# A change to a kernel

A Trainium2 kernel in raw Bass. Each change is traced through the code before it is run; then its result is given, and at the end why.

## The inputs

From the reference program:

~~~python
D_MODEL = 1024
BATCH = 1
SEQ = 256
DEPTH = 1
NSA_HEADS = 8
NSA_KV_GROUPS = 2
NSA_HEAD_DIM = 64
NSA_WIDTH = NSA_HEADS * NSA_HEAD_DIM
NSA_KV_WIDTH = NSA_KV_GROUPS * NSA_HEAD_DIM
CMP_LEN = 32
CMP_STRIDE = 16
CMP_HIDDEN = 256
SEL_BLOCK = 64
SEL_TOPN = 16
WINDOW = 512
Q_BLOCK = 128
ROPE_THETA = 500000.0
ROPE_DIM = NSA_HEAD_DIM // 4
RET_HEADS = 4
RET_QK_DIM = 128
RET_V_DIM = 256
RET_QK_WIDTH = RET_HEADS * RET_QK_DIM
RET_V_WIDTH = RET_HEADS * RET_V_DIM
RET_CHUNK = 128
RET_ROPE_BASE = 10000.0
RMS_EPS = 1e-6
GN_EPS = 1e-6
PROJ_SIZES = (
    NSA_WIDTH,
    NSA_KV_WIDTH,
    NSA_KV_WIDTH,
    NSA_KV_WIDTH,
    NSA_KV_WIDTH,
    NSA_KV_WIDTH,
    NSA_KV_WIDTH,
    NSA_HEADS * 3,
    NSA_WIDTH,
    RET_QK_WIDTH,
    RET_QK_WIDTH,
    RET_V_WIDTH,
    RET_V_WIDTH,
    D_MODEL,
    D_MODEL,
)
PROJ_TOTAL = sum(PROJ_SIZES)
N_MEM = 256
SSD_EXPAND = 2
D_INNER = SSD_EXPAND * D_MODEL
SSD_HEAD_DIM = 64
SSD_HEADS = D_INNER // SSD_HEAD_DIM
def setup_inputs(seed=0):
    out = dict(first_inputs(seed))
    for name, value in second_inputs(seed + 1).items():
        if name != "x":
            out[name + "_2"] = value
    return out
def setup_inputs(seed=0):
    import zlib
    import numpy as np
    out = dict(_drawn_inputs(seed))
    spreads = {}
    factors = {'b_nsa_gate': 3.271,
     'cmp_pe_k': 8.0,
     'cmp_pe_v': 6.053,
     'norm_mix_2': 2.699,
     'conv_b_2': 3.283,
     'ssd_norm_2': 3.26,
     'q_a_norm_2': 8.0,
     'kv_a_norm_2': 6.017,
     'norm_xattn_2': 8.0,
     'norm_mem_2': 8.0,
     'b_router_group_2': 29.56,
     'b_router_expert_2': 34.92,
     'norm_final_2': 7.885,
     'd_skip_2': 3.025,
     'norm_moe_2': 8.0}
    for name, (base, spread) in spreads.items():
        noise = np.random.default_rng([zlib.crc32(name.encode()), seed]).standard_normal(out[name].shape)
        drawn = base * np.exp(spread * noise) if base else spread * noise
        out[name] = jnp.asarray(drawn.astype(out[name].dtype))
    for name, factor in factors.items():
        out[name] = (out[name] * factor).astype(out[name].dtype)
    return out
~~~

## The kernel

This version passes the check below. Parts that the changes do not touch are left out, as marked.

~~~python
import numpy as np
import concourse.bass as bass
from concourse import mybir
from contextlib import ExitStack
P, TT, S, DM = 128, 2, 256, 1024
UW = 2048
NRAW, NSPL = 3, 3
NSHARE = 21
EPS = 1e-6
TWO_PI = 6.283185307179586
PI_PARTS = (6.28125, 1.93500518798828125e-3, 3.019916050561733e-7)
NEXP = 32
# ... lines 13 to 23 left out
for _n, _w in (("ident", 128), ("tri", 128), ("stri", 128), ("ones", 128), ("cmpmask", 30), ("cos", 16), ("sin", 16),
# ... lines 25 to 32 left out
def unit_plan():
    plan = []
    def add(name, src, rows, cols, nk=4):
        for i, k0 in enumerate(range(0, rows // P, nk)):
            plan.append((name, i, src, k0 * P, min(nk, rows // P - k0), cols))
    def add_pair(name, src):
        for i in range(2):
            for half in range(2):
                plan.append((f"{name}{half}", i, src, 512 * i, 4, r(512 * half, 512 * half + 512)))
# ... lines 42 to 99 left out
def bank_plan(units):
    G, W, O, ends = [], [], [], {}
# ... lines 102 to 150 left out
    G += [("m", j) for j in range(4)]
    gemm("rt", [("rt", 0)])
    W += [("kT", 0), ("Sc", 0), ("Tc", 0)]
    W += [("S", 0)]
    for u in range(16):
        W += [("S", u + 1)] * (u < 15) + [("T", u)]
    O += [("Oc", 0), ("Oc", 1)] + [("O", q) for q in range(4)]
    for h in range(4):
        W += [("QK", h), ("A", h)]
        O += [("R", h)]
    W += [("ya1", 0), ("ya1", 1)]
    ends[("ya1", 1)] = max(i for i, u in enumerate(units) if u[0] == "ya1")
    W += [("mem", j) for j in range(3)] + [("xk0", 0), ("xk0", 1)]
    ends[("xk0", 1)] = max(i for i, u in enumerate(units) if u[0] == "xk0")
    O += [("mem", 3)]
    W += [("qa", 0), ("qa", 1), ("ck", 0), ("kp", 0), ("mQ", 0), ("mS", 0)]
    for u in range(16):
        if u % 2 == 0 and u < 14:
            W += [("mQ", u // 2 + 1)]
# ... lines 170 to 176 stand in the diff
        O += [("Y", i)]
    W += [("ys1", 0), ("ys1", 1)]
    ends[("ys1", 1)] = max(i for i, u in enumerate(units) if u[0] == "ys1")
    W += [("xS", 0), ("xT", 0), ("xS", 1), ("xT", 1), ("xS", 2), ("xS", 3), ("xT", 2), ("xT", 3)]
    O += [("xO", h) for h in range(4)]
    W += [("rtt", 0), ("ds", 0), ("cn", 0), ("od", 0), ("pT", 0), ("ws", 0)]
    jobs = {}
    counts = [0] * 8
    for pool, banks in ((G, (0, 1, 2, 3)), (W, (4, 5, 6)), (O, (7,))):
        for i, j in enumerate(pool):
            b = banks[i % len(banks)]
            full = None if j in ends else counts[b]
            counts[b] += j not in ends
            jobs[j] = (b, i // len(banks), full, ends.get(j), i)
    total = [sum(1 for j in jobs.values() if j[0] == b) for b in range(8)]
    return jobs, total
def program(nc, x_d, mem_d, pos_d, cst_d, sml_d, dec_d, npost_d, nfin_d, w_d, ew_d, out_d):
# ... lines 194 to 208 left out
    with ctx:
        base = 16512
        def at(name, off, shape, dt=f32):
            n = 4 if dt != bf16 else 2
            size = n * int(np.prod(shape[1:]))
            assert off + size <= 229344, (name, off + size)
            return nc.alloc_sbuf_tensor_at(name, shape, dt, offset=off)
        KB = 1024
# ... lines 217 to 225 left out
        identb = at("identb", o, [P, P], bf16); o += 256
        negb = at("negb", o, [P, P], bf16); o += 256
# ... lines 228 to 234 left out
        C = lambda n: sub(CONST, cst, n)
        D = lambda n: sub(SMALL, sml, n)
        ident, tri, stri, ones = C("ident"), C("tri"), C("stri"), C("ones")
# ... lines 238 to 273 left out
        hg = at("hg", a + 2 * KB, [P, 4, 120])
        a += 4 * KB
        pT = at("pT", a, [P, 2, 512])
        cs = at("cs", a + 2 * KB, [P, 16, 15])
        a += 4 * KB
        tmp = at("tmp", a, [P, 2, 512])
        vcb = at("vcb", a + 2 * KB, [P, 2, 4, 64])
        kcT = at("kcT", a + 1920, [P, 32])
        a += 4 * KB
        a = A
        pa = at("pa", a, [P, TT, 416])
        pb = at("pb", a + 3328, [P, TT, 288])
        gmT = at("gmT", a, [P, 8, S])
        a += 8 * KB
        qm = at("qm", a, [P, TT, 1536])
        a += 12 * KB
        vm = at("vm", a, [P, TT, DM])
        ymT = at("ymT", a, [P, 8, S])
# ... lines 292 to 298 stand in the diff
        b0 = a
        km = at("km", a, [P, 16, S])
        a += 16 * KB
        qmT = at("qmT", a, [P, 2, 512])
        a += 4 * KB
        pr2 = at("pr2", a, [P, 2, 384])
        a += 3 * KB
        pT2 = at("pT2", a, [P, 2, 384])
        a += 3 * KB
        cv = at("cv", a, [P, 2, 2, S])
        a += 4 * KB
        dts = at("dts", a, [P, 8, 64])
        a += 2 * KB
        zt = at("zt", A, [P, TT, 2048])
        btok = at("btok", A + 16 * KB, [P, 512])
        st = at("st", A + 18 * KB, [P, 512])
        xtok = at("xtok", b0, [P, TT, 2048])
        segM = at("segM", b0 + 16 * KB, [P, 2, 512])
        cbm = at("cbm", b0 + 20 * KB, [P, 2, 512])
        xd = at("xd", b0 + 24 * KB, [P, 512])
        carried = at("carried", b0 + 32 * KB, [P, 512])
        yt = at("yt", b0 + 26 * KB, [P, 2, 512])
        m2hi = at("m2hi", b0, [P, 8, S], f32r)
        m2lo = at("m2lo", b0 + 8 * KB, [P, 8, S], f32r)
        kx = at("kx", A + 8 * KB, [P, 8, S])
        vx = at("vx", A + 16 * KB, [P, TT, DM])
        qx = at("qx", A + 24 * KB, [P, 8, S])
        px = at("px", A + 32 * KB, [P, 2, 512])
        pxT = at("pxT", A + 36 * KB, [P, 2, 512])
        a = [A + 8 * KB]
        def small(name, shape, dt=f32):
            size = ((2 if dt == bf16 else 4) * int(np.prod(shape[1:])) + 31) // 32 * 32
            t = at(name, a[0], shape, dt)
            a[0] += size
# ... lines 333 to 364 left out
        negid = negb
# ... lines 366 to 382 left out
        def sem(name):
            if name not in sems:
                sems[name] = ctx.enter_context(nc.semaphore(name))
            return sems[name]
# ... lines 387 to 391 left out
        def pj(job):
            return ps[JOBS[job][0]]
        def wait_full(eng, job):
            b, _, full, end, _ = JOBS[job]
            if end is not None:
                eng.wait_ge(weights_used, end + 1)
            else:
                eng.wait_ge(bank_full[b], full + 1)
        def wait_done(eng, job):
            b, k = JOBS[job][:2]
            eng.wait_ge(bank_done[b], k + 1)
        def release(ins, job):
            ins.then_inc(bank_done[JOBS[job][0]], 1)
# ... lines 405 to 408 left out
        def _(sp):
# ... lines 410 to 431 left out
            for n, (j, part, u) in enumerate(RING):
# ... lines 433 to 447 left out
                if part == 0:
                    sp.wait_ge(sem("over_ready"), 1)
                    which = sp.value_load(overi[0:1, 0, k:k + 1], min_val=0, max_val=NEXP - 1)
                    more = sp.value_load(overi[0:1, 1, k:k + 1], min_val=0, max_val=1)
                    further[k] = (which, more)
                which, more = further[k]
                sp.dma_start(dst, ew_d[bass.ds(which * 3 + part, 1), :, :].rearrange("u p n -> (u p) n"), cond=more > 0).then_inc(ring_loaded[n % NRING], 16)
# ... lines 455 to 461 left out
        def _(pool):
            def lo(n, width):
                pool.wait_ge(hi_ready, n + 1)
                j = n % NSPL
                for a in range(0, width, UW // 4):
                    c = slice(a, min(a + UW // 4, width))
                    ins = pool.tensor_tensor(wlo[:, j, c], raw[:, j, c], whi[:, j, c].bitcast(f32), ALU.subtract)
# ... lines 469 to 474 left out
        def _(act):
# ... lines 476 to 495 left out
            def copy(job, dst, cols=slice(None), scale=1.0, rows=slice(None)):
# ... lines 497 to 508 left out
            for name, c0, w in (("qn", 0, 512), ("kv1", 512, 512), ("kv2", 1024, 280)):
                hi_upto(UNIT[name][0] + 2)
                hi_upto(UNIT[name][1] + 2)
                for t in range(TT):
                    copy((name, t), nq[:, t, c0:c0 + w], slice(0, w))
# ... lines 514 to 539 left out
            act.activation(pr[:, 0, :].rearrange("p (h c) -> p h c", c=32)[:, :, 0:15], cs[:, :, :], ACT.Exp).then_inc(sem("cmp_exp"), 1)
            copy(("Tc", 0), pT[:, 0, :])
            def exps(S_, u, p_buf, sums, width0):
                act.wait_ge(sem("max_ready"), MAXN[(S_, u)])
                for t in range(TT):
                    c = slice(0, width0) if t == 0 else slice(width0, width0 + S)
                    k = 2 * (u % 8)
                    ins = act.activation(p_buf[:, c], pj((S_, u))[:, c], ACT.Exp, bias=stat[:, NMAX + k + t:NMAX + k + t + 1],
                                         accum_out=stat[:, sums + k + t:sums + k + t + 1])
# ... lines 549 to 555 left out
                exps("S", u, pr[:, u % 2, :], SUMS, P)
# ... lines 557 to 608 left out
            for t in range(TT):
                for i in range(2):
                    wait_done(act, (f"wo{i}", t))
                    d = slice(512 * i, 512 * i + 512)
# ... lines 613 to 623 left out
            def conv_first(i):
                for j in range(2):
# ... lines 626 to 631 left out
                    for c in range(2):
                        k = 4 * i + 2 * j + c
                        act.activation(cv[:, j, c, :], pj(job)[:, c * S:c * S + S], ACT.Identity,
                                       scale=sml[:, CW + 72 + k:CW + 73 + k], bias=sml[:, CB_ + k:CB_ + k + 1]).then_inc(sem("conv_first"), 1)
# ... lines 636 to 670 left out
            copy(("mQ", 0), qmT[0:96, 0, :], rows=slice(0, 96))
            for u in range(16):
                if u % 2 == 0 and u < 14:
# ... lines 674 to 676 left out
                    copy(("mQ", p), qmT[0:96, p % 2, :], rows=slice(0, 96))
# ... lines 678 to 692 left out
            act.activation(dts[:, 1, :], dts[:, 1, :], ACT.Exp).then_inc(sem("dt_exp"), 1)
            act.activation(dts[:, 5, 0:32], D("a_log"), ACT.Exp).then_inc(sem("dt_exp"), 1)
            act.wait_ge(sem("dt_one"), 1)
            act.activation(dts[:, 3, :], dts[:, 2, :], ACT.Ln).then_inc(sem("dt_ln"), 1)
            hi_upto(UNIT["ym1"][1] + 2)
            wait_full(act, ("acum", 0))
            act.activation(dts[:, 6, 32:64], pj(("acum", 0))[:, 32:64], ACT.Exp).then_inc(sem("eac_ready"), 1)
            wait_done(act, ("acum", 0))
            act.activation(dts[:, 6, 0:32], dts[:, 6, 0:32], ACT.Exp).then_inc(sem("dte_ready"), 1)
            copy(("Bt", 0), btok[:, :])
            for i in range(8):
                copy(("xt", i), xtok[:, i // 4, i % 4 * 512:i % 4 * 512 + 512])
            def scan_unit(n, half):
                hi_upto(UNIT[n][half] + 2)
                if half == 0:
# ... lines 708 to 711 left out
                        wait_full(act, (n, j))
                        act.activation(zt[:, j, 512 * k:512 * k + 512], pj((n, j))[:, :], ACT.Tanh, scale=0.5).then_inc(sem("tanh_z"), 1)
                    else:
                        release(tanh_half((n, j), gsT[:, 4 * k + 2 * j:4 * k + 2 * j + 2, :]), (n, j))
            def y_hi(g):
                hi_parts("y", 4 * g + 4, 8 if g < 2 else -8, D("g_ssd"), 4 * g)
            def y_square(i):
                g, t = i // 2, i % 2
                if i:
                    act.wait_ge(sem("squares_y"), i)
                act.wait_ge(sem("y_gated"), i + 1)
                act.activation(yt[:, 1, :], zt[:, t, 512 * g:512 * g + 512], ACT.Square, accum_out=stat[:, STAT["y"] + i:STAT["y"] + i + 1]).then_inc(sem("squares_y"), 1)
            wait_done(act, ("ym1", 1))
            scan_unit("z0", 0)
            scan_unit("z0", 1)
            for i in range(8):
                g, t = i // 2, i % 2
                for q in (2 * i, 2 * i + 1):
# ... lines 730 to 736 stand in the diff
                    if g >= 1:
                        wait_full(act, ("off", g - 1))
                    copy(("state", g), st[:, :])
                for unit in SCAN_FILL[i]:
                    scan_unit(*unit)
                if i in (3, 5, 7):
                    y_hi(i // 2 - 1)
            y_square(7)
            hi_upto(UNIT["ys0"][1] + 2)
            y_hi(3)
            hi_upto(UNIT["ys1"][-1] + 2)
            act.wait_ge(weights_used, UNIT["ys1"][-1] + 1)
            act.dma_start(xhi[:, 8:16, :].bitcast(f32), mem_parts_d[0]).then_inc(sem("mem_back"), 16)
            act.dma_start(xlo[:, 8:16, :].bitcast(f32), mem_parts_d[1]).then_inc(sem("mem_back"), 16)
            act.dma_start(kx[:, 0:4, :], mem_keys_d).then_inc(sem("keys_back"), 16)
            hi_upto(UNIT["wp1"][0] + 2)
            for t in range(TT):
                hi_upto(UNIT["wp1"][1] + 1 + t)
# ... lines 755 to 796 left out
            act.activation(negid[:, :], ident, ACT.Copy, scale=-1.0)
# ... lines 798 to 806 left out
            act.activation(rtl[:, 2, 0:8], rtl[:, 2, 0:8], ACT.Exp).then_inc(sem("router_exp"), 1)
# ... lines 808 to 812 left out
            act.activation(rtl[:, 2, 8:10], rtl[:, 2, 8:10], ACT.Exp).then_inc(sem("router_exp"), 1)
# ... lines 814 to 842 left out
            for i in range(2):
                d = slice(512 * i, 512 * i + 512)
# ... lines 845 to 849 left out
        def _(dve):
# ... lines 851 to 853 left out
            def do(ins):
                steps[0] += 1
                ins.then_inc(sem("dve_step"), 1)
            def sync():
                dve.wait_ge(sem("dve_step"), steps[0])
# ... lines 859 to 887 left out
            def lo_parts(name, nct, k0, gain=None, c0=0):
                for c in range(c0, nct):
# ... lines 890 to 894 left out
                    if gain is None:
                        ins = v.tensor_tensor(xlo[:, k0 + c, :], src, xhi[:, k0 + c, :].bitcast(f32), ALU.subtract)
                    else:
                        ins = v.scalar_tensor_tensor(xlo[:, k0 + c, :], src, gain[:, c:c + 1], xhi[:, k0 + c, :].bitcast(f32), ALU.mult, ALU.subtract)
                    if c % 2 or c == nct - 1:
                        release(ins, job)
            def copy(job, dst, rows=slice(None), cols=slice(None)):
                wait_full(dve, job)
                release(v.tensor_copy(dst, pj(job)[rows, cols]), job)
            def rotate(x1, x2, cos, sin, t4, ready, nth=1):
# ... lines 905 to 909 left out
                do(v.tensor_tensor(x1, t4[0], t4[1], ALU.subtract))
# ... lines 911 to 913 left out
            def lo_halves(first, last):
                for n in range(first, last + 1):
                    dve.wait_ge(hi_ready, n + 1)
                    for q in range(2):
                        a = WIDTH[n] // 2 + q * UW // 4
                        c = slice(a, min(a + UW // 4, WIDTH[n]))
                        if a >= WIDTH[n]:
                            continue
                        ins = v.tensor_tensor(wlo[:, n % NSPL, c], raw[:, n % NRAW, c], whi[:, n % NSPL, c].bitcast(f32), ALU.subtract)
# ... lines 923 to 929 left out
            v.tensor_copy(identb[:, :], ident).then_inc(sem("masks_ready"), 1)
            v.tensor_copy(negb[:, :], C("negmask")).then_inc(sem("masks_ready"), 1)
            dve.wait_ge(sem("masks_ready"), 2)
            v.tensor_tensor(C("negmask"), tri, ident, ALU.subtract).then_inc(sem("masks_ready"), 1)
# ... lines 934 to 973 left out
            cosb = C("cos").rearrange("p (t d) -> p t d", t=TT).unsqueeze(2).to_broadcast([P, TT, 14, 8])
            sinb = C("sin").rearrange("p (t d) -> p t d", t=TT).unsqueeze(2).to_broadcast([P, TT, 14, 8])
# ... lines 976 to 987 left out
            for kv in range(2):
                pe_ = D("pe_k") if kv == 0 else D("pe_v")
                for j in range(2):
                    for g in range(2):
                        for late in range(2):
                            src = pj(("cT", 0))[64 * g:64 * g + 64, kv * S:kv * S + S].rearrange("p (c r) -> p r c", r=16)[:, j::2, late:late + 15]
                            dst = xcf[64 * j:64 * j + 64, kv, 8 * late:8 * late + 8, 15 * g:15 * g + 15]
                            code = pe_[64 * j:64 * j + 64, 8 * late:8 * late + 8].unsqueeze(2).to_broadcast([64, 8, 15])
# ... lines 996 to 1004 left out
            v.tensor_tensor(xclo[:, :, :, :], xcf[:, :, :, :], xchi[:, :, :, :].bitcast(f32), ALU.subtract).then_inc(sem("xclo_ready"), 1)
            lo_halves(16, 20)
            copy(("hs", 0), pT[0:30, 0, :], rows=slice(0, 30))
# ... lines 1008 to 1035 left out
            release(v.tensor_tensor(cs4, pj(("Sc", 0))[:, :].rearrange("p (t h c) -> p t h c", t=TT, c=32)[:, :, :, 0:15],
                                    C("cmpmask").rearrange("p (t c) -> p t c", t=TT).unsqueeze(2).to_broadcast([P, TT, 8, 15]), ALU.add), ("Sc", 0))
# ... lines 1038 to 1042 left out
            v.tensor_tensor(cs[:, :, :], cs[:, :, :], col(CMAX, 16).unsqueeze(2).to_broadcast([P, 16, 15]), ALU.subtract).then_inc(sem("cmp_scores"), 1)
# ... lines 1044 to 1058 left out
            def compressed_out(t):
                wait_full(dve, ("Oc", t))
                release(v.tensor_tensor(oacc[:, t, :].rearrange("p (h d) -> p h d", d=64), pj(("Oc", t))[:, :].rearrange("p (h d) -> p h d", d=64),
                                        col(CGATE + 8 * t, 8).unsqueeze(2).to_broadcast([P, 8, 64]), ALU.mult), ("Oc", t))
            def attention_out(q):
                br, h0 = q // 2 + 1, 4 * (q % 2)
# ... lines 1065 to 1069 left out
                do(v.tensor_tensor(gf, col(RSUM + k, 8).rearrange("p (h t) -> p h t", t=TT),
                                   gates[:, :, h0:h0 + 4, br].rearrange("p t h -> p h t"), ALU.mult))
                sync()
                src = pj(("O", q))[:, :].rearrange("p (h t d) -> p h t d", t=TT, d=64)
                for t in range(TT):
                    ins = v.tensor_tensor(tmp[:, t, 0:256].rearrange("p (h d) -> p h d", d=64), src[:, :, t, :],
                                          gf[:, :, t].unsqueeze(2).to_broadcast([P, 4, 64]), ALU.mult)
                release(ins, ("O", q))
                wait_done(dve, ("O", q))
                for t in range(TT):
                    d = oacc[:, t, 64 * h0:64 * h0 + 256]
# ... lines 1081 to 1087 left out
            for u in range(16):
                if u < 15:
                    maxima(("S", u + 1), P, u + 1)
                copy(("T", u), pT[:, u % 2, 0:384], cols=slice(0, 384))
                if u in (0, 4):
                    silu_gate(f"zr{u // 4}", zrT, u)
                if u in (3, 5):
# ... lines 1095 to 1097 left out
                    rotate(qkh[:, t, :, 0:64], qkh[:, t, :, 64:128], rc[:, t, :].unsqueeze(1).to_broadcast([P, 8, 64]),
                           rs_[:, t, :].unsqueeze(1).to_broadcast([P, 8, 64]),
# ... lines 1100 to 1103 left out
            def gated_parts(job, gate, k0):
# ... lines 1105 to 1110 left out
                release(v.tensor_tensor(xlo[:, k0:k0 + 2, :], rows, xhi[:, k0:k0 + 2, :].bitcast(f32), ALU.subtract), job)
            def merged_parts(name, i, gate, other, hi, lo):
                jobs = [(f"{name}{i}", j) for j in range(2)]
                rows = [pj(job)[:, :].rearrange("p (c s) -> p c s", s=S) for job in jobs]
                tiles_ = [slice(4 * i + 2 * j, 4 * i + 2 * j + 2) for j in range(2)]
# ... lines 1116 to 1125 left out
                for j in range(2):
                    release(v.scalar_tensor_tensor(lo[:, tiles_[j], :], rows[j], 0.5, hi[:, tiles_[j], :].bitcast(f32), ALU.mult, ALU.subtract), jobs[j])
# ... lines 1128 to 1130 left out
            for h in range(4):
# ... lines 1132 to 1142 left out
                for t in range(TT):
                    ins = v.tensor_scalar(xn[:, t, h * S:h * S + S], pj(("R", h))[:, t * S:t * S + S],
                                          tmp[:, 0, 16 + 2 * t:17 + 2 * t], tmp[:, 0, 20 + t:21 + t], ALU.subtract, ALU.mult)
# ... lines 1146 to 1157 left out
            def low_rows(j):
                dve.wait_ge(sem("or_gated"), j + 1)
                dve.wait_ge(sem("or_hi"), j + 1)
                d = slice(2 * j, 2 * j + 2)
                release(v.tensor_tensor(xlo[:, d, :], pj(("or", j))[:, :].rearrange("p (c s) -> p c s", s=S), xhi[:, d, :].bitcast(f32), ALU.subtract), ("or", j))
# ... lines 1163 to 1219 left out
            def rotate_full(job, x1, x2, cos, sin, t2, to1, to2, scale=1.0):
# ... lines 1221 to 1226 left out
                do(v.tensor_tensor(to1, t2[0], x2, ALU.subtract))
# ... lines 1228 to 1234 left out
            for t in range(TT):
                release(v.tensor_tensor(dts[:, 0, 32 * t:32 * t + 32], pj(("pa", t))[:, 0:32], D("dt_b"), ALU.add), ("pa", t))
# ... lines 1237 to 1268 left out
            for i in range(3):
                for t in range(TT):
# ... lines 1271 to 1274 left out
                    rotate_full((f"wq{i}", t), quarters(src, 0), quarters(src, 16), cos2[:, t, :].unsqueeze(1).to_broadcast([P, n, 16]),
                                sin2[:, t, :].unsqueeze(1).to_broadcast([P, n, 16]),
# ... lines 1277 to 1279 left out
            release(v.tensor_copy(km[64:96, :, :], pj(("kp", 0))[0:32, 0:S].unsqueeze(1).to_broadcast([32, 16, S])), ("kp", 0))
# ... lines 1281 to 1283 left out
            def latent_out(q):
# ... lines 1285 to 1290 left out
                for t in range(TT):
                    for c in range(2):
                        d = qm[:, t, 384 * q + 192 * c:384 * q + 192 * c + P].rearrange("p (h d) -> p h d", d=64)
                        ins = v.tensor_tensor(d, src[:, 2 * c:2 * c + 2, t, :], rs2[:, 2 * c:2 * c + 2, t].unsqueeze(2).to_broadcast([P, 2, 64]), ALU.mult)
                release(ins, ("mO", q))
            maxima(("mS", 0), P, 0)
            for u in range(16):
                if u < 15:
                    maxima(("mS", u + 1), P, u + 1)
                copy(("mT", u), pT2[:, u % 2, :], cols=slice(0, 384))
# ... lines 1301 to 1310 left out
            vv_, e_, one, ln_, den, msk = dts[:, 0, :], dts[:, 1, :], dts[:, 2, :], dts[:, 3, :], dts[:, 4, :], dts[:, 7, :]
# ... lines 1312 to 1323 left out
            do(v.tensor_tensor(ln_, ln_, msk, ALU.add))
            sync()
            do(v.tensor_tensor(ln_, ln_, e_, ALU.mult))
            sync()
            do(v.tensor_tensor(ln_, ln_, den, ALU.mult))
            sync()
            do(v.scalar_tensor_tensor(dts[:, 0, :], vv_, 0.0, ln_, ALU.max, ALU.add))
            sync()
            dt3 = dts[:, 0, :].rearrange("p (t h) -> p t h", t=TT)
            do(v.tensor_tensor(dts[:, 1, :].rearrange("p (t h) -> p t h", t=TT), dt3, dts[:, 5, 0:32].unsqueeze(1).to_broadcast([P, TT, 32]), ALU.mult))
            sync()
            v.tensor_scalar(dts[:, 1, :], dts[:, 1, :], -1.0, None, ALU.mult).then_inc(sem("adt_ready"), 1)
            for i in range(2):
                for j in range(2):
                    job = (f"ym{i}", j)
                    wait_full(dve, job)
                    wait_done(dve, (f"gm{i}", j))
                    c = slice(4 * i + 2 * j, 4 * i + 2 * j + 2)
# ... lines 1342 to 1351 stand in the diff
                g, t = i // 2, i % 2
# ... lines 1353 to 1364 stand in the diff
            wait_full(dve, ("xt", 7))
            seg_operand(0)
            seg_operand(1)
            zs = [0]
            def z_silu(k):
                for t in range(TT):
                    zs[0] += 1
                    dve.wait_ge(sem("tanh_z"), zs[0])
                    d = zt[:, t, 512 * k:512 * k + 512]
                    release(v.scalar_tensor_tensor(d, d, 1.0, pj((f"z{k}", t))[:, :], ALU.add, ALU.mult), (f"z{k}", t))
            z_silu(0)
            def y_lo(g):
                lo_parts("y", 4 * g + 4, 8 if g < 2 else -8, D("g_ssd"), 4 * g)
            def y_norm(g):
                dve.wait_ge(sem("squares_y"), 2 * g + 2)
                rstd("y", 2, 512, 2 * g)
                for t in range(TT):
                    d = zt[:, t, 512 * g:512 * g + 512]
                    v.tensor_scalar(d, d, col(STAT["y"] + RSTD + 2 * g + t), None, ALU.mult).then_inc(sem("y_ready"), 1)
            def state_operand(g):
                wait_done(dve, ("xt", g))
                if g:
                    wait_full(dve, ("state", g - 1))
                v.tensor_tensor(xd[:, :].rearrange("p (h d) -> p h d", d=64), xtok[:, 0, 512 * g:512 * g + 512].rearrange("p (h d) -> p h d", d=64),
                                weight[:, 8 * g:8 * g + 8].unsqueeze(2).to_broadcast([P, 8, 64]), ALU.mult).then_inc(sem("xd_ready"), 1)
            state_operand(0)
            for i in range(8):
# ... lines 1392 to 1395 left out
                for q in (2 * i, 2 * i + 1):
                    wait_done(dve, ("seg", q))
                    for k in range(4):
                        h = 8 * g + 4 * (q % 2) + k
                        ins = v.scalar_tensor_tensor(segM[:, q % 2, P * k:P * k + P], segE[:, q % 2, P * k:P * k + P],
                                                     dts[:, 0, 32 * t + h:32 * t + h + 1], cbm[:, t, P * g:P * g + P], ALU.mult, ALU.mult)
                    ins.then_inc(sem("segM_ready"), 1)
                if t == 1:
                    wait_full(dve, ("off", g))
                    release(v.tensor_tensor(carried[:, :].rearrange("p (h d) -> p h d", d=64), pj(("off", g))[:, :].rearrange("p (h d) -> p h d", d=64),
                                            eac[:, 8 * g:8 * g + 8].unsqueeze(2).to_broadcast([P, 8, 64]), ALU.mult), ("off", g))
# ... lines 1407 to 1417 left out
                wait_done(dve, ("xt", 4 * t + g))
# ... lines 1419 to 1421 left out
                do(v.tensor_tensor(y3, xg, D("d_skip")[:, 8 * g:8 * g + 8].unsqueeze(2).to_broadcast([P, 8, 64]), ALU.mult))
# ... lines 1423 to 1466 left out
            def cross_lo(h):
                hi_seen[0] += 1
                dve.wait_ge(sem("xhi_ready"), hi_seen[0])
                release(v.tensor_tensor(xlo[:, 8 + 2 * h:10 + 2 * h, :], pj(("xO", h))[:, :].rearrange("p (c s) -> p c s", s=S),
                                        xhi[:, 8 + 2 * h:10 + 2 * h, :].bitcast(f32), ALU.subtract), ("xO", h))
# ... lines 1472 to 1494 left out
            copy(("rt", 0), lgt[:, :], rows=slice(0, 36), cols=slice(0, S))
# ... lines 1496 to 1501 left out
            def first_of(src, w, mx, out):
                do(v.tensor_reduce(col(mx, 2), src, AX.X, ALU.max))
                sync()
                do(v.tensor_tensor(out, src, col(mx, 2).unsqueeze(2).to_broadcast([P, TT, w]), ALU.is_equal))
# ... lines 1506 to 1508 left out
                it = C("iota")[:, 0:w].unsqueeze(1).to_broadcast([P, TT, w])
# ... lines 1510 to 1513 left out
                do(v.tensor_tensor(out, it, col(mx + 2, 2).unsqueeze(2).to_broadcast([P, TT, w]), ALU.is_equal))
# ... lines 1515 to 1518 left out
            v.tensor_tensor(rtl[:, 2, 0:8].rearrange("p (t w) -> p t w", t=TT), R3(0, 4), col(G0, 2).unsqueeze(2).to_broadcast([P, TT, 4]), ALU.subtract).then_inc(sem("router_arg"), 1)
# ... lines 1520 to 1522 left out
            for t in range(TT):
                do(v.tensor_tensor(R3(4, 32)[:, t, :].rearrange("p (g e) -> p g e", e=8), elog[:, t, :, :],
                                   R3(1, 4)[:, t, :].unsqueeze(2).to_broadcast([P, 4, 8]), ALU.add))
# ... lines 1526 to 1532 left out
            v.tensor_tensor(rtl[:, 2, 8:10], col(E2, 2), col(E1, 2), ALU.subtract).then_inc(sem("router_arg"), 1)
            ALL4 = lambda t, w: t.unsqueeze(2).to_broadcast([P, 4, w])
# ... lines 1535 to 1538 left out
            def pick_rows(g, at_, n=2):
                do(v.tensor_tensor(hit[:, :, 0:n, :], C("iota").unsqueeze(1).unsqueeze(1).to_broadcast([P, 4, n, 2 * TS]),
                                   at_.rearrange("p n c -> p c n").unsqueeze(3).to_broadcast([P, 4, n, 2 * TS]), ALU.is_equal))
                sync()
                v.tensor_tensor(pick[:, g % 2, :, :].rearrange("p t (n s) -> p t n s", n=2), hit[:, 0:2, :, :], hit[:, 2:4, :, :], ALU.add).then_inc(sem("pick_ready"), 1)
            def rows_out(g, half):
                dve.wait_ge(sem("gathered"), 2 * g + half + 1)
                k = slice(4 * half, 4 * half + 4)
                v.tensor_tensor(xw[:, g % 2, k, :], ps[1 + half][:, :].rearrange("p (k s) -> p k s", k=4),
                                D("g_moe")[:, k].unsqueeze(2).to_broadcast([P, 4, 4 * TS]), ALU.mult).then_inc(sem("rows_ready"), 1)
            wait_full(dve, ("ds", 0))
            release(v.tensor_tensor(prod[:, :, :, :].rearrange("p c t e -> p c (t e)"), oh[:, :, :, :].rearrange("p c t e -> p c (t e)"),
                                    pj(("ds", 0))[:, 0:64].unsqueeze(1).to_broadcast([P, 2, 64]), ALU.mult), ("ds", 0))
# ... lines 1552 to 1577 left out
            do(v.tensor_tensor(prod[:, :, :, :].rearrange("p c t e -> p (c t) e"), oh[:, :, :, :].rearrange("p c t e -> p (c t) e"),
                               tally[:, 0, :].unsqueeze(1).to_broadcast([P, 4, NEXP]), ALU.mult))
# ... lines 1580 to 1584 left out
            do(v.tensor_tensor(before_, before_, first_slot, ALU.subtract))
# ... lines 1586 to 1591 left out
            do(v.tensor_tensor(codes[:, :, :], final.unsqueeze(1).to_broadcast([P, NPAIR, 4]),
                               C("first").unsqueeze(2).to_broadcast([P, NPAIR, 4]), ALU.subtract))
            for i in range(4):
                ins = v.tensor_scalar(diag[:, i, :], ident, choice[:, 4, i:i + 1], None, ALU.mult)
# ... lines 1596 to 1608 left out
            def y_lo(j):
                dve.wait_ge(sem("y_hi_ready"), j + 1)
                for b in range(2):
                    mine, other = slice(2 * TS * b, 2 * TS * b + 2 * TS), slice(2 * TS * (1 - b), 2 * TS * (1 - b) + 2 * TS)
                    ins = v.scalar_tensor_tensor(yhl[other, b, :], ps[3][mine, :], wslot[mine, PLACE[j]:PLACE[j] + 1],
                                                 yhl[mine, b, :].bitcast(f32), ALU.mult, ALU.subtract)
                ins.then_inc(sem("y_lo_ready"), 1)
            def slot_weights():
# ... lines 1617 to 1619 left out
                do(v.scalar_tensor_tensor(upto[:, :, :], pair_first.unsqueeze(1).to_broadcast([P, 4, NPAIR + 1]), 2.0 * TS,
# ... lines 1621 to 1624 left out
                do(v.tensor_tensor(which_pair[:, :, :], upto[:, :, 0:NPAIR], upto[:, :, 1:NPAIR + 1], ALU.subtract))
# ... lines 1626 to 1634 left out
                v.tensor_tensor(which_slot[:, :, :], islot[:, :].unsqueeze(1).to_broadcast([P, 4, P]), ALL4(local, P), ALU.is_equal).then_inc(sem("which_ready"), 1)
# ... lines 1636 to 1638 left out
            def further():
                wide = lambda m: m.unsqueeze(1).to_broadcast([P, NOVER, NEXP])
                nth = C("iota")[:, 0:NOVER]
                do(v.tensor_tensor(mval[:, :, :], nth.unsqueeze(2).to_broadcast([P, NOVER, NEXP]), wide(tally[:, 0, :]), ALU.subtract))
# ... lines 1643 to 1675 left out
            for i in range(2):
                d = slice(512 * i, 512 * i + 512)
# ... lines 1678 to 1697 left out
            for i in range(2):
                d = slice(512 * i, 512 * i + 512)
# ... lines 1700 to 1702 left out
        def _(pe):
            mm = nc.tensor.matmul
            def begin(job):
                b, k = JOBS[job][:2]
                if k:
                    pe.wait_ge(bank_done[b], k)
            def end(ins, job):
                assert JOBS[job][3] is None
                ins.then_inc(bank_full[JOBS[job][0]], 1)
# ... lines 1712 to 1725 left out
            def gemm_unit_tm(name, part, hi, lo, k0=0, kt=8, after=None):
# ... lines 1727 to 1730 left out
                for t in range(TT):
# ... lines 1732 to 1734 left out
                    for k in range(nk):
                        tok = slice(t * P, t * P + P)
# ... lines 1737 to 1742 left out
            def gemm_unit_fm(name, part, hi, lo, k0=0, kt=8, after=None, cols=None):
# ... lines 1744 to 1747 left out
                for c in cols or range(nc_ // P):
# ... lines 1749 to 1751 left out
                    for k in range(nk):
                        cc = slice(c * P, c * P + P)
# ... lines 1754 to 1766 left out
            def pair_ends(a, b, hi, lo, k0=0):
                w = {}
                for t in range(TT):
                    for name in (a, b):
# ... lines 1771 to 1773 left out
                        tok = slice(t * P, t * P + P)
# ... lines 1775 to 1780 left out
            def transposes(name, nct, src, ready=None, count=0):
                if nct == 8 and ready:
                    for t in range(TT):
                        pe.wait_ge(sem(ready), count - 1 + t)
                        for c in range(nct):
# ... lines 1786 to 1788 left out
                            ins = nc.tensor.transpose(pj(job)[:, c % 2 * S + t * P:c % 2 * S + t * P + P], src(t, c), ident)
# ... lines 1790 to 1794 left out
                for c in range(nct):
# ... lines 1796 to 1798 left out
                    for t in range(TT):
                        ins = nc.tensor.transpose(pj(job)[:, c % 2 * S + t * P:c % 2 * S + t * P + P], src(t, c), ident)
# ... lines 1801 to 1804 left out
            def scores(job, q, k, mask=True):
                begin(job)
                b = pj(job)
                mm(b[:, 0:P], identb[:, :], negb[:, :], start=True, stop=False)
                mm(b[:, 0:P], q[:, 0:P], k[:, 0:P], start=False, stop=True)
                mm(b[:, P:S], q[:, P:S], k[:, 0:P], start=True, stop=True)
                mm(b[:, S:S + P], identb[:, :], negb[:, :], start=True, stop=False)
                end(mm(b[:, S:S + P], q[:, P:S], k[:, P:S], start=False, stop=True), job)
            def weights_transposed(job, p, n, sjob=None):
# ... lines 1814 to 1816 left out
                for i in range(n):
                    ins = nc.tensor.transpose(pj(job)[:, i * P:i * P + P], p[:, i * P:i * P + P], ident)
# ... lines 1819 to 1838 left out
            for k, c in enumerate((512, 896)):
                for t in range(TT):
                    ins = nc.tensor.transpose(pj(("cT", 0))[:, k * S + t * P:k * S + t * P + P], nq[:, t, c:c + P], ident)
            end(ins, ("cT", 0))
            begin(("kT", 0))
            for k, c in enumerate((640, 768)):
                for t in range(TT):
                    ins = nc.tensor.transpose(pj(("kT", 0))[:, k * S + t * P:k * S + t * P + P], nq[:, t, c:c + P], ident)
# ... lines 1847 to 1862 left out
            for c in range(4):
                ins = nc.tensor.transpose(pj(("hid", 0))[:, 32 * c:32 * c + 30], pT[0:30, 0, c * P:c * P + P], ident[0:30, 0:30])
# ... lines 1865 to 1870 left out
            for half in range(2):
                mm(pj(("kvc", 0))[:, 0:30], w2k[:, half, :], hv[:, half, :], start=half == 0, stop=half == 1)
            for g in range(2):
                for half in range(2):
                    ins = mm(pj(("kvc", 0))[0:15, 64 + 64 * g:128 + 64 * g], hv[:, 2 + half, 15 * g:15 * g + 15], w2v[:, half, :],
                             start=half == 0, stop=half == 1)
# ... lines 1877 to 1921 left out
            def ret_transposed(h):
                begin(("QK", h))
                for k in range(2):
                    for t in range(TT):
                        ins = nc.tensor.transpose(pj(("QK", h))[:, k * S + t * P:k * S + t * P + P], qk[:, t, 512 * k + P * h:512 * k + P * h + P], ident)
# ... lines 1927 to 1983 left out
            for t in range(TT):
                ins = nc.tensor.transpose(pj(("kp", 0))[0:32, t * P:t * P + P], pb[:, t, 256:288], ident)
# ... lines 1986 to 1989 left out
            for c in range(8):
# ... lines 1991 to 1993 left out
                for k in range(2):
                    o_ = pj(job)[:, c % 2 * S:c % 2 * S + S]
                    cc = slice(c * P, c * P + P)
# ... lines 1997 to 2003 left out
            for j in range(4):
                job, t, i = ("vv", j), j // 2, j % 2
                begin(job)
                for k in range(2):
                    tok, cc = slice(t * P, t * P + P), slice(512 * i, 512 * i + 512)
# ... lines 2009 to 2012 left out
            def latent_queries(p):
# ... lines 2014 to 2016 left out
                for c in range(2):
                    for t in range(TT):
                        h = 2 * p + c
                        ins = nc.tensor.transpose(pj(("mQ", p))[0:96, c * S + t * P:c * S + t * P + P], qm[:, t, 96 * h:96 * h + 96], ident)
# ... lines 2021 to 2035 left out
                weights_transposed(("mT", u), pr2[:, u % 2, :], 3, ("mS", u))
                if u:
                    h = u - 1
                    if h == 0:
                        wait_done(pe, ("vv", 3))
                    outputs(("mO", h // 4), ("mT", h), pT2[:, h % 2, :], lambda t: vm[:, t, 64 * h:64 * h + 64], h % 4)
            outputs(("mO", 3), ("mT", 15), pT2[:, 1, :], lambda t: vm[:, t, 64 * 15:64 * 16], 3)
            fm("gm1", 1, xhi, xlo)
            wait_done(pe, ("mO", 3))
            def om_tile(t, c):
                return qm[:, t, 192 * c:192 * c + P]
            transposes("om", 8, om_tile)
            for i in range(2):
                gemm(f"ym{i}", fm, xhi, xlo, 8, after=None if i else "om")
            pe.wait_ge(sem("adt_ready"), 1)
            pe.wait_ge(sem("silu_done"), 12)
            begin(("acum", 0))
            b = pj(("acum", 0))
            mm(b[:, 0:32], tri, dts[:, 1, 0:32], start=True, stop=True)
            mm(b[:, 32:64], tri, dts[:, 1, 32:64], start=True, stop=True)
            end(mm(b[:, 64:96], ones, dts[:, 1, 0:32], start=True, stop=True), ("acum", 0))
            begin(("Bt", 0))
            for g in range(4):
                ins = nc.tensor.transpose(pj(("Bt", 0))[:, g * P:g * P + P], xbc[:, 16 + g, 0:P], ident)
            end(ins, ("Bt", 0))
            for t in range(TT):
                begin(("CB", t))
# ... lines 2063 to 2068 stand in the diff
                    ins = nc.tensor.transpose(pj(("xt", i))[:, k * P:k * P + P], xbc[:, 4 * (i % 4) + k, i // 4 * P:i // 4 * P + P], ident)
                end(ins, ("xt", i))
            def scan_unit(n, half):
                (tm if n[0] == "z" else fm)(n, half, xhi, xlo)
            def y_transposed(g):
                pe.wait_ge(sem("y_ready"), 2 * g + 2)
                for c in range(4 * g, 4 * g + 4):
                    job = ("y", c // 2)
                    if c % 2 == 0:
                        begin(job)
                    for t in range(TT):
                        ins = nc.tensor.transpose(pj(job)[:, c % 2 * S + t * P:c % 2 * S + t * P + P], zt[:, t, c * P:c * P + P], ident)
                    if c % 2:
                        end(ins, job)
            scan_unit("z0", 0)
            scan_unit("z0", 1)
            for i in range(8):
                g, t = i // 2, i % 2
# ... lines 2087 to 2093 stand in the diff
                    end(mm(pj(("state", g))[:, :], btok[:, g * P:g * P + P], xd[:, :], start=True, stop=True), ("state", g))
                else:
                    begin(("off", g))
                    wait_done(pe, ("state", g))
                    end(mm(pj(("off", g))[:, :], xbc[:, 20 + g, P:S], st[:, :], start=True, stop=True), ("off", g))
                for unit in SCAN_FILL[i]:
                    scan_unit(*unit)
                if i in (3, 5, 7):
                    y_transposed(i // 2 - 1)
                begin(("Y", i))
                pe.wait_ge(sem("segM_ready"), 2 * i + 2)
                for k in range(8):
                    c = 512 * g + 64 * k
                    ins = mm(pj(("Y", i))[:, 64 * k:64 * k + 64], segM[:, k // 4, k % 4 * P:k % 4 * P + P], xtok[:, t, c:c + 64], start=True, stop=True)
                end(ins, ("Y", i))
            def ssd_out(i, g):
                fm(f"ys{i}", g, xhi, xlo, 8 if g < 2 else -8, 16, None if i else "y")
            ssd_out(0, 0)
# ... lines 2112 to 2140 left out
            def cross_transposed(h):
                begin(("xT", h))
                pe.wait_ge(sem("px_ready"), 2 * h + 2)
                for k in range(2):
                    for t in range(TT):
                        ins = nc.tensor.transpose(pj(("xT", h))[:, k * S + t * P:k * S + t * P + P], px[:, h % 2, t * S + k * P:t * S + k * P + P], ident)
# ... lines 2147 to 2177 left out
            for t in range(TT):
                for i in range(2):
                    wait_done(pe, (f"xo{i}", t))
                for c in range(8):
# ... lines 2182 to 2184 left out
                    ins = nc.tensor.transpose(pj(job)[:, c % 2 * S + t * P:c % 2 * S + t * P + P], x[:, t, c * P:c * P + P], ident)
# ... lines 2186 to 2198 left out
            for t in range(TT):
                ins = nc.tensor.transpose(pj(("rtt", 0))[:, 64 * t:64 * t + 36], lgt[:, t * P:t * P + P], ident[0:36, 0:36])
            end(ins, ("rtt", 0))
            def keep_clock(n, bank=7):
                for _ in range(n):
                    mm(ps[bank][:, :], ident, cst[:, 0:512], start=True, stop=True)
            def rest(k, t):
                pe.wait_ge(sem("first_part") if k == 1 else sem("next_part"), t + 1)
                for h in range(2):
                    if k == 1:
                        mm(ps[2 * t + h][:, :], ident, xn[:, t, 512 * h:512 * h + 512], start=True, stop=False)
# ... lines 2210 to 2222 left out
            def gather(g, half):
# ... lines 2224 to 2226 left out
                out = ps[1 + half]
                for k in range(4 * half, 4 * half + 4):
# ... lines 2229 to 2236 left out
            end(mm(b[:, 32:64], ones, msum[:, 0, :], start=False, stop=True, skip_group_check=True), ("ds", 0))
            begin(("cn", 0))
            for t in range(TT):
                ins = mm(pj(("cn", 0))[0:32, 0:P], msum[:, t, :], ones, start=t == 0, stop=t == 1)
# ... lines 2241 to 2246 left out
            for k, m in enumerate((before, ident)):
                ins = mm(pj(("od", 0))[:, 32 * k:32 * k + 32], flt[:, :], m[0:32, 0:32], start=k == 0, stop=k == 1, skip_group_check=True)
            end(ins, ("od", 0))
            def code_rows():
                pe.wait_ge(sem("diag_ready"), 1)
                begin(("pT", 0))
                for i in range(4):
                    ins = mm(pj(("pT", 0))[:, i * P:i * P + P], ones, diag[:, i, :], start=i == 0, stop=i == 3, skip_group_check=True)
# ... lines 2255 to 2265 left out
            def act_transposed(j):
                pe.wait_ge(sem("gated"), j + 1)
                for f in range(2):
                    ins = nc.tensor.transpose(ps[0][:, 256 + 2 * TS * f:256 + 2 * TS * f + 2 * TS], ac[:, f * P:f * P + P], ident[0:2 * TS, 0:2 * TS])
# ... lines 2270 to 2297 left out
            def residual_in():
                for b in range(4, 8):
                    pe.wait_ge(bank_done[b], TOTAL[b])
                for t in range(TT):
                    for h in range(2):
                        mm(ps[4 + 2 * t + h][:, :], ident, x[:, t, 512 * h:512 * h + 512], start=True, stop=False)
# ... lines 2304 to 2326 left out
def constants():
# ... lines 2328 to 2333 left out
    put("ident", np.eye(P))
    put("tri", p[:, None] <= p[None, :])
    put("stri", p[:, None] > p[None, :])
    put("ones", np.ones((P, P)))
# ... lines 2338 to 2414 left out
~~~

## The check

Each version is built for the chip and then run in the instruction-level simulator with its race detector on. The run must end, and the outputs must be finite and agree with the reference within bounds. A version can fail by a data race, a semaphore race, a deadlock, NaN or inf, wrong values, a read of memory that it has not written, or a refusal by the build. The simulator fills memory that was never written with NaN and refuses most reads of bytes that still belong to an earlier tile.

## Change 1, to the kernel above

~~~diff
--- before.py
+++ after.py
@@ -170,7 +170,7 @@
         W += [("mS", u + 1)] * (u < 15) + [("mT", u)]
     O += [("mO", q) for q in range(4)]
     W += [("acum", 0), ("Bt", 0), ("CB", 0), ("CB", 1)]
-    W += [("xt", i) for i in range(8)]
+    W += [("sums", 0)] + [("xt", i) for i in range(8)]
     for i in range(8):
         W += [("seg", 2 * i), ("seg", 2 * i + 1)]
         W += [("state" if i % 2 == 0 else "off", i // 2)]
@@ -292,7 +292,10 @@
         a += 8 * KB
         xbc = at("xbc", a, [P, 24, S])
         gsT = at("gsT", a, [P, 8, S])
-        segR = at("segR", a + 8 * KB, [P, 2, 512])
+        segR = at("segR", a + 8 * KB, [64, 2, 512], f32r)
+        sums = at("sums", a + 16 * KB, [64, TT, P], f32r)
+        onesr = at("onesr", a + 17 * KB, [64, P], f32r)
+        which = at("which", a + 18 * KB, [64, 32])
         segE = at("segE", a + 12 * KB, [P, 2, 512])
         ropetmp2 = at("ropetmp2", a + 20 * KB, [P, 4, S])
         a += 24 * KB
@@ -730,7 +733,13 @@
                     if q >= 2:
                         act.wait_ge(sem("segM_ready"), q - 1)
                     wait_full(act, ("seg", q))
-                    release(act.activation(segE[:, q % 2, :], pj(("seg", q))[:, :], ACT.Exp), ("seg", q))
+                    if q == 0:
+                        act.wait_ge(sem("sums_negated"), 1)
+                    for k in range(4):
+                        h = 32 * t + 8 * g + 4 * (q % 2) + k
+                        c = slice(P * k, P * k + P)
+                        ins = act.activation(segE[:, q % 2, c], pj(("seg", q))[:, c], ACT.Exp, bias=dts[:, 4, h:h + 1])
+                    release(ins, ("seg", q))
                 if i:
                     y_square(i - 1)
                 if t == 0:
@@ -1342,10 +1351,10 @@
                     release(v.scalar_tensor_tensor(ymT[:, c, :], gmT[:, c, :], 1.0, pj(job)[:, :].rearrange("p (c s) -> p c s", s=S), ALU.add, ALU.mult), job)
             wait_full(dve, ("acum", 0))
             dve.wait_ge(sem("eac_ready"), 1)
+            v.tensor_scalar(dts[:, 4, :], pj(("acum", 0))[:, 0:64], -1.0, None, ALU.mult).then_inc(sem("sums_negated"), 1)
             do(v.tensor_copy(dts[:, 7, 0:32], pj(("acum", 0))[:, 0:32]))
             sync()
             release(v.tensor_tensor(dts[:, 6, 0:32], pj(("acum", 0))[:, 64:96], dts[:, 7, 0:32], ALU.subtract), ("acum", 0))
-            adt = dts[:, 1, :].rearrange("p (t h) -> p t h", t=TT)
             eac, weight = dts[:, 6, 32:64], dts[:, 7, 32:64]
             def seg_operand(q):
                 i, k = q // 2, q % 2
@@ -1353,12 +1362,21 @@
                 if q >= 2:
                     wait_full(dve, ("seg", q - 2))
                 h0 = 8 * g + 4 * k
-                v.tensor_tensor(segR[:, q % 2, :].rearrange("p (h l) -> p h l", l=P), tri.unsqueeze(1).to_broadcast([P, 4, P]),
-                                adt[:, t, h0:h0 + 4].unsqueeze(2).to_broadcast([P, 4, P]), ALU.mult).then_inc(sem("segR_ready"), 1)
+                v.tensor_tensor(segR[:, q % 2, :].rearrange("p (h l) -> p h l", l=P), sums[:, t, :].bitcast(f32).unsqueeze(1).to_broadcast([64, 4, P]),
+                                which[:, h0:h0 + 4].unsqueeze(2).to_broadcast([64, 4, P]), ALU.mult).then_inc(sem("segR_ready"), 1)
             for t in range(TT):
                 wait_full(dve, ("CB", t))
                 release(v.tensor_tensor(cbm[:, t, :].rearrange("p (g l) -> p g l", l=P), pj(("CB", t))[:, :].rearrange("p (g l) -> p g l", l=P),
                                         tri.unsqueeze(1).to_broadcast([P, 4, P]), ALU.mult), ("CB", t))
+            wait_full(dve, ("sums", 0))
+            do(v.tensor_copy(sums[:, :, :], pj(("sums", 0))[0:64, 0:S].rearrange("p (t l) -> p t l", t=TT)))
+            sync()
+            lower = slice(32, 64)
+            release(v.tensor_tensor(sums[lower, :, :], pj(("sums", 0))[lower, 0:S].rearrange("p (t l) -> p t l", t=TT), sums[lower, :, :].bitcast(f32), ALU.subtract), ("sums", 0))
+            do(v.tensor_copy(onesr[:, :], ones[0:64, :]))
+            do(v.tensor_tensor(which[:, :], ident[0:64, 0:32], ident[0:64, 32:64], ALU.add))
+            wait_done(dve, ("sums", 0))
+            sync()
             dve.wait_ge(sem("dte_ready"), 1)
             do(v.tensor_tensor(weight, dts[:, 0, 0:32], dts[:, 6, 0:32], ALU.mult))
             sync()
@@ -2063,6 +2081,11 @@
                 for g in range(4):
                     ins = mm(pj(("CB", t))[:, g * P:g * P + P], xbc[:, 16 + g, t * P:t * P + P], xbc[:, 20 + g, t * P:t * P + P], start=True, stop=True)
                 end(ins, ("CB", t))
+            begin(("sums", 0))
+            for t in range(TT):
+                for half in range(2):
+                    ins = mm(pj(("sums", 0))[32 * half:32 * half + 32, t * P:t * P + P], dts[:, 1, 32 * t:32 * t + 32], tri, start=True, stop=True)
+            end(ins, ("sums", 0))
             for i in range(8):
                 begin(("xt", i))
                 for k in range(4):
@@ -2087,7 +2110,8 @@
                 for q in (2 * i, 2 * i + 1):
                     begin(("seg", q))
                     pe.wait_ge(sem("segR_ready"), q + 1)
-                    end(mm(pj(("seg", q))[:, :], stri, segR[:, q % 2, :], start=True, stop=True), ("seg", q))
+                    mm(pj(("seg", q))[:, :], onesr[:, :], segR[:, q % 2, :], start=True, stop=False)
+                    end(mm(pj(("seg", q))[:, :].rearrange("p (h l) -> p h l", l=P), negb[:, :], identb[:, :].unsqueeze(1).to_broadcast([P, 4, P]), start=False, stop=True), ("seg", q))
                 if t == 0:
                     begin(("state", g))
                     pe.wait_ge(sem("xd_ready"), g + 1)
~~~

### Trace

**Step 1. The hunks.**
- `bank_plan`: job `("sums", 0)` enters W between `("CB", 1)` and `("xt", 0)`. W rotates over banks 4, 5, 6.
- Layout: `segR` becomes [64, 2, 512] f32r at a+8K. New are `sums` (a+16K, 1024 B), `onesr` (a+17K, 512 B) and `which` (a+18K, 128 B), all inside `xbc`.
- ACT: the seg Exp becomes four 128-column Exps with bias `dts[:, 4, h:h+1]`, behind `sums_negated`.
- DVE: writes `dts[:, 4, :]`; drops `adt`; `segR` = `sums` × `which`; a block builds `sums`, `onesr`, `which`.
- PE: four matmuls fill job `sums`; seg becomes an f32r matmul plus a bf16 mask matmul.

**Step 2. Bank order.** Does the extra job break a rotation? The W order is acum, Bt, CB0, CB1, sums, xt0…; PE issues them in that order, `sums` after the CB loop and before the xt loop. Each `begin` waits for the job three back: CB1 on acum, sums on Bt, xt0 on CB0, xt1 on CB1, xt2 on sums, seg0 on xt5, state0 on xt7, seg2 on seg0. After the insertion every job still looks three back, merely in another bank. Counts and `TOTAL` are computed in `bank_plan`, and the `ends` jobs are handled there too.

**Step 3. Deadlock.** Can the new chain close a cycle? `sums` needs Bt done, which ACT gives by `copy(("Bt", 0), btok[:, :])`. ACT gets there after `wait_done(act, ("acum", 0))`, met by the DVE release of acum, which precedes the CB work. DVE then takes CB0, CB1, sums, and only afterwards waits for `dte_ready` and xt7. xt2 needs sums released; DVE releases it without needing any xt. `wait_done(dve, ("sums", 0))` follows DVE's own release. `sums_negated` is raised before any of this and ACT waits for it at q = 0, far later. No cycle.

**Step 4. Bytes under `xbc`.** `xbc[:, c, :]` is 1 KiB per c. So `sums` covers c=16, `onesr` half of c=17, `which` the start of c=18: all of them B. The printed readers of B are the Bt transposes and `xbc[:, 16 + g, t * P:...]` in CB, both issued on PE before job sums. DVE writes only after `wait_full(dve, ("sums", 0))`; the PSUM page of the Trainium skill says matmuls start and complete in program order, so that count covers those reads. `off` reads `xbc[:, 20 + g, P:S]`, at a+20K and up, clear of everything new. `gsT` takes a..a+8K, `segR` a+8..12K and `segE` a+12..16K. The scan tiles `xtok`, `segM`, `cbm`, `xd`, `yt` start at b0 = a+24K, and `zt`, `btok`, `st` lie below a. The first `segR` write still stands behind `wait_full(dve, ("xt", 7))`. The bytes are free.

**Step 5. `dts[:, 4, :]`.** This slot was `den`, last read by `do(v.tensor_tensor(ln_, ln_, den, ALU.mult))` followed by `sync()`. The new write reads acum columns 0:64 after `dve.wait_ge(sem("eac_ready"), 1)`, so ACT's read of that bank has finished; ACT touches the job no more. PE rewrites the bank (CB1) after the acum release, an instruction behind the new one on the strict FIFO VectorE and behind a `sync()`. ACT reads the slot after `sums_negated`. Ordered throughout.

**Step 6. The sums matmuls.** lhsT `dts[:, 1, 32t:32t+32]` is [128, 32], rhs `tri` [128, 128], output rows 0:32 then 32:64, columns t·128. Start partitions 0 and 32 are legal column tiles with M = 32. Each starts and stops alone, so clearing bits in a shared quadrant harms nothing: t=0's data is not cleared and is not added to again. Both halves hold acum[h, l] = Σ_{k≤l} a[k, h]. The read `[0:64, 0:256]` covers exactly what is written. `adt_ready` was awaited before acum.

**Step 7. The DVE block.** The copy rounds to f32r in 64 rows; `sync()` orders it before the subtraction, which reads rows 32:64 and writes psum − hi there. That operation has one PSUM and one SBUF tensor input, all starting at partition 32. Rows 0:32 hold hi, rows 32:64 lo. `which` adds `ident[0:64, 0:32]` and `ident[0:64, 32:64]`, both at partition 0: it is 1 at p = h and p = 32+h. `wait_done` covers the lo write and the last `sync()` covers `onesr` and `which`, before `seg_operand(0)`. PE reads `onesr` after `segR_ready`, raised behind that sync. All three tiles are written before their first read.

**Step 8. seg values.** For q=0, t=0, g=0, h0=0: segR[p, h, l] is hi or lo at p = h or 32+h, else 0. With `onesr` as stationary (K=64, M=128), out[s, (h, l)] = hi + lo = acum[l], for each s. The second matmul adds Σ_k negb[k, s]·ident[k, l] = negb[l, s]. In `scores`, negb stands as [query, key] and masks key > query, so here s > l is masked, agreeing with `tri` in `cbm` (s ≤ l). The bias subtracts acum[s]. The former `stri` × (tri·a) gave Σ_{s<k≤l} a[k], the same difference. Two f32r parts keep the precision near fp32. Without the mask exp could overflow for s > l and inf·0 would give NaN; the mask prevents that, given the size of `negmask`, whose line is left out but which serves the softmaxes.

**Step 9. Heads.** Middle trip i=5: g=2, t=1; q=11 gives ACT h = 32+16+4+k = 52+k. DVE reads `dts[:, 0, 32 * t + h]` with h = 8·2+4+k = 20+k, so 52+k: equal. Last, q=15: 32+24+4+3 = 63, inside 64. `seg_operand(15)`: h0 = 24+4 = 28, `which[:, 28:32]` in range.

**Step 10. Reuse of buffers.** `segR[q % 2]` is rewritten after seg q−2 is full, now raised by the second matmul, behind the f32r one. `segE` keeps `segM_ready >= q-1`. Only the fourth Exp releases; ScalarE's queue is strict FIFO, so the earlier three are done and `wait_done(dve, ("seg", q))` is sound.

**Step 11. Legality and `negb`.** Both operands of the first seg matmul are f32r written as f32r; both of the second are bf16; `scores` already mixes types within one accumulation. Width is 512 in one bank, and the broadcast rhs is [P, 4, P] against the output split alike. `negid = negb` is overwritten by `act.activation(negid[:, :], ident, ...)`, after the whole scan in ACT order, and ACT has waited for every seg job full by then. Other writers of `identb` or `negb` in left-out lines are not visible.

**Step 12. Names.** In `_(sp)`, `which` is assigned locally, and `sums` in `exps` is a parameter; neither disturbs the tiles. A rebinding in an unseen line cannot be checked.

**Step 13. Weighing.** No printed line gives a fault. The riskiest access is the write of `sums`, `onesr` and `which` over B, closed by `wait_full(dve, ("sums", 0))`. The remaining doubt lies in the builder's view of the column tile at 32 and the broadcast moving operand. The forecast is a pass.

Verdict before the run: it passes the check (chance of passing: 82 in 100).

### Result

The version passed the check.

## Why change 1 passed

A near version failed with a data race:

~~~text
RaceCondition: Single-core race (core 0)
READ(sums_109) without proper synchronization with prior op WRITE(carried_119) which is DVE instruction #780, but this READ is only synchronized with DVE instructions through #768.
Prior Instruction I-4512 : DVE TensorTensor wait:S[bank_full5]>=37 out=[dt.float32@carried_119_set:[[512, 128], [1, 512]]] in=[dt.float32@ps5_set:[[512, 128], [1, 512]], dt.float32@dts_108_set+416:[[512, 128], [1, 8], [0, 64]]] op=AluOpType.mult  update:S[bank_done5]++1
[cut]
~~~

From that version to this one (the hunks that bear on the fault; 3 others are left out):

~~~diff
--- before.py
+++ after.py
@@ -294,4 +294,7 @@
         gsT = at("gsT", a, [P, 8, S])
         segR = at("segR", a + 8 * KB, [64, 2, 512], f32r)
+        sums = at("sums", a + 16 * KB, [64, TT, P], f32r)
+        onesr = at("onesr", a + 17 * KB, [64, P], f32r)
+        which = at("which", a + 18 * KB, [64, 32])
         segE = at("segE", a + 12 * KB, [P, 2, 512])
         ropetmp2 = at("ropetmp2", a + 20 * KB, [P, 4, S])
@@ -310,7 +313,4 @@
         dts = at("dts", a, [P, 8, 64])
         a += 2 * KB
-        sums = at("sums", a, [64, TT, P], f32r)
-        onesr = at("onesr", a + KB, [64, P], f32r)
-        which = at("which", a + KB + 512, [64, 32])
         zt = at("zt", A, [P, TT, 2048])
         btok = at("btok", A + 16 * KB, [P, 512])
@@ -1378,4 +1369,13 @@
                 release(v.tensor_tensor(cbm[:, t, :].rearrange("p (g l) -> p g l", l=P), pj(("CB", t))[:, :].rearrange("p (g l) -> p g l", l=P),
                                         tri.unsqueeze(1).to_broadcast([P, 4, P]), ALU.mult), ("CB", t))
+            wait_full(dve, ("sums", 0))
+            do(v.tensor_copy(sums[:, :, :], pj(("sums", 0))[0:64, 0:S].rearrange("p (t l) -> p t l", t=TT)))
+            sync()
+            lower = slice(32, 64)
+            release(v.tensor_tensor(sums[lower, :, :], pj(("sums", 0))[lower, 0:S].rearrange("p (t l) -> p t l", t=TT), sums[lower, :, :].bitcast(f32), ALU.subtract), ("sums", 0))
+            do(v.tensor_copy(onesr[:, :], ones[0:64, :]))
+            do(v.tensor_tensor(which[:, :], ident[0:64, 0:32], ident[0:64, 32:64], ALU.add))
+            wait_done(dve, ("sums", 0))
+            sync()
             dve.wait_ge(sem("dte_ready"), 1)
             do(v.tensor_tensor(weight, dts[:, 0, 0:32], dts[:, 6, 0:32], ALU.mult))
@@ -2087,4 +2082,9 @@
                     ins = mm(pj(("CB", t))[:, g * P:g * P + P], xbc[:, 16 + g, t * P:t * P + P], xbc[:, 20 + g, t * P:t * P + P], start=True, stop=True)
                 end(ins, ("CB", t))
+            begin(("sums", 0))
+            for t in range(TT):
+                for half in range(2):
+                    ins = mm(pj(("sums", 0))[32 * half:32 * half + 32, t * P:t * P + P], dts[:, 1, 32 * t:32 * t + 32], tri, start=True, stop=True)
+            end(ins, ("sums", 0))
             for i in range(8):
                 begin(("xt", i))
~~~

The easiest place to break is where the three long-lived tiles lie. `sums` and `which` are read by every `seg_operand` call, and `onesr` by the first matmul of every seg job, so all must survive the whole scan.

The near version put `sums` at `a` just after `dts`. From `b0` the sizes 16+4+3+3+4+2 KiB put that at `b0 + 32 * KB`, the address of `carried`. `carried` takes 2048 B per partition and covers `sums` (1024 B), `onesr` (at +1024) and `which` (at +1536). The message names this pair: DVE #780 writes `carried`. Its input `dts_108_set+416` is element 6·64+32, the first group of `eac`, hence `off` 0. The read of `sums` is ordered only through #768. That read is likely a later `seg_operand`; its instruction is cut.

Here the tiles lie at `a + 16 * KB`, `a + 17 * KB` and `a + 18 * KB`, over the B part of `xbc`. No printed scan tile covers that range. B must be dead first, so the job follows the CB matmuls. `wait_full(dve, ("sums", 0))` then orders the writes behind the Bt and CB reads, since TensorE matmuls complete in program order (the PSUM page).

The deciding rule is that a live tile's bytes take no write of another tile; the message shows the race detector reporting the unordered pair.

The trace in hindsight. Step 4 decided it: it laid out the `xbc` bytes and found the last readers of B. No printed line shows a step false. The wording of step 5, that the acum release is "an instruction behind the new one", should not be read as the very next one: `v.tensor_copy(dts[:, 7, 0:32], ...)` stands between, so it is the second behind. The order still holds. Step 4's list of scan tiles omits `carried`, which starts at `b0 + 32 * KB`, above `xbc`.

The size of `negmask` (step 8), the operand types in `scores` (step 11) and unseen rebindings (step 12) rested on left-out lines. The pass settles for this check that the mask is large enough, the mixed accumulation and column tile 32 build, and the values agree. It settles nothing about the chip, which was not run.

To carry over. When a change adds tiles at hand-set addresses, list every tile whose byte range overlaps theirs, including ones declared later by another base, and compare the last read of the new tile with the first write of each that is written after it, and the last read of each earlier one with the first write of the new tile.
